# A change to a kernel

A Trainium2 kernel in raw Bass. Each change is traced through the code before it is run; then its result is given, and at the end why.

## The inputs

From the reference program:

~~~python
D_MODEL = 1024
BATCH = 1
SEQ = 1024
DEPTH = 1
DEC_BATCH = 1
DEC_SEQ = 512
PAST_LEN = 128
MLA_HEADS = 4
MLA_NOPE = 128
MLA_ROPE = 64
MLA_VDIM = 128
MLA_Q_LORA = 256
MLA_KV_LORA = 128
MLA_WIDTH = MLA_HEADS * MLA_VDIM
MLA_SCALE = (MLA_NOPE + MLA_ROPE) ** -0.5
ROPE_BASE = 10000.0
Q_BLOCK = 128
POOL_WINDOWS = (2, 4, 8, 16)
POOL_GROUPS = len(POOL_WINDOWS)
POOL_WIDTH = D_MODEL // 4
POOL_GROUP_DIM = POOL_WIDTH // POOL_GROUPS
GLA_HEADS = 4
GLA_WIDTH = D_MODEL // 4
GLA_KEY = GLA_WIDTH // 2
GLA_DK = GLA_KEY // GLA_HEADS
GLA_DV = GLA_WIDTH // GLA_HEADS
GLA_GATE_RANK = 16
GLA_GATE_NORM = 16.0
GLA_CHUNK = 64
MIX_WIDTH = MLA_WIDTH + POOL_WIDTH + GLA_WIDTH
NORM_EPS = 1e-6
IN_SIZES = (MLA_Q_LORA, MLA_KV_LORA, MLA_ROPE, MLA_WIDTH,
            POOL_WIDTH, POOL_WIDTH,
            GLA_KEY, GLA_KEY, GLA_WIDTH, GLA_GATE_RANK, GLA_GATE_RANK, GLA_WIDTH)
IN_COLS = sum(IN_SIZES)
IN_SPLITS = tuple(int(v) for v in np.cumsum(IN_SIZES)[:-1])
def setup_inputs(seed: int = 0) -> dict:
    key = jax.random.key(seed)
    ks = jax.random.split(key, 20)
    f32 = jnp.float32
    def nrm(k, shape, fan_in):
        return jax.random.normal(k, shape, f32) * (fan_in ** -0.5)
    def gain(k, shape):
        return 1.0 + 0.02 * jax.random.normal(k, shape, f32)
    return {
        "x_prompt": jax.random.normal(ks[0], (BATCH, SEQ, D_MODEL), f32),
        "x_sample": jax.random.normal(ks[1], (DEC_BATCH, DEC_SEQ, D_MODEL), f32),
        "norm_g": gain(ks[2], (DEPTH, D_MODEL)),
        "w_in": nrm(ks[3], (DEPTH, D_MODEL, IN_COLS), D_MODEL),
        "q_norm_g": gain(ks[4], (DEPTH, MLA_Q_LORA)),
        "w_uq": nrm(ks[5], (DEPTH, MLA_Q_LORA, MLA_HEADS * (MLA_NOPE + MLA_ROPE)), MLA_Q_LORA),
        "kv_norm_g": gain(ks[6], (DEPTH, MLA_KV_LORA)),
        "w_ukv": nrm(ks[7], (DEPTH, MLA_KV_LORA, MLA_HEADS * (MLA_NOPE + MLA_VDIM)), MLA_KV_LORA),
        "w_pool": nrm(ks[8], (DEPTH, POOL_GROUPS, POOL_GROUP_DIM, POOL_GROUP_DIM), POOL_GROUP_DIM),
        "pool_scale": gain(ks[9], (DEPTH, POOL_WIDTH)),
        "gk_up_fwd": nrm(ks[10], (DEPTH, GLA_GATE_RANK, GLA_KEY), GLA_GATE_RANK),
        "gk_bias_fwd": 0.1 * jax.random.normal(ks[11], (DEPTH, GLA_KEY), f32),
        "gk_up_bwd": nrm(ks[12], (DEPTH, GLA_GATE_RANK, GLA_KEY), GLA_GATE_RANK),
        "gk_bias_bwd": 0.1 * jax.random.normal(ks[13], (DEPTH, GLA_KEY), f32),
        "gla_norm_g": gain(ks[14], (DEPTH, GLA_DV)),
        "w_out": nrm(ks[15], (DEPTH, MIX_WIDTH, D_MODEL), MIX_WIDTH),
        "final_norm_g": gain(ks[16], (D_MODEL,)),
    }
def setup_inputs(seed=0):
    import zlib
    import numpy as np
    out = dict(_drawn_inputs(seed))
    spreads = {}
    factors = {'norm_g': 4.099,
     'q_norm_g': 34.569,
     'kv_norm_g': 31.957,
     'pool_scale': 85.51,
     'gk_up_fwd': 2.953,
     'gk_bias_fwd': 34.724,
     'gk_up_bwd': 2.968,
     'gk_bias_bwd': 35.704,
     'gla_norm_g': 200.0,
     'final_norm_g': 23.486}
    for name, (base, spread) in spreads.items():
        noise = np.random.default_rng([zlib.crc32(name.encode()), seed]).standard_normal(out[name].shape)
        drawn = base * np.exp(spread * noise) if base else spread * noise
        out[name] = __import__('jax').numpy.asarray(drawn.astype(out[name].dtype))
    for name, factor in factors.items():
        out[name] = (out[name] * factor).astype(out[name].dtype)
    return out
~~~

## The kernel

This version passes the check below. Parts that the changes do not touch are left out, as marked.

~~~python
from contextlib import ExitStack
from dataclasses import dataclass
import concourse.bass as bass
from concourse import mybir
F32 = mybir.dt.float32
F32R = mybir.dt.float32r
ALU = mybir.AluOpType
ACT = mybir.ActivationFunctionType
AX_X = mybir.AxisListType.X
P = 128
D_MODEL = 1024
SEQS = ((0, 1024), (1024, 512))
NT = 1536
TILES = NT // P
KT = D_MODEL // P
BLK = 512
TB = NT // BLK
EPS = 1e-6
Z_LR, Z_K, Z_Q, Z_V, Z_U, Z_CQ, Z_CKV = 0, 1, 2, 3, 5, 7, 9
# ... lines 20 to 23 left out
CHUNK = 64
CHUNKS = NT // CHUNK
FWD, BWD = 0, 1
HEADS = 4
GATE_RANK = 16
# ... lines 29 to 31 left out
AFTER_Z = Z_PLAIN * NT * 4
H_BYTES = KT * NT * 4
MLA_AT = AFTER_Z
MLA_BYTES = 4 * NT * 4
SBUF_BYTES = 212224
SUMS_AT = SBUF_BYTES - 2 * CHUNKS * (CHUNK + 1) * 4
class Region:
    def __init__(self, nc, at, end=SBUF_BYTES):
        self.nc, self.at, self.end = nc, at, end
# ... lines 41 to 45 left out
        at, self.at = self.at, self.at + -(-size // 32) * 32
        assert self.at <= self.end, (name, self.at, self.end)
        return self.nc.alloc_sbuf_tensor_at(name, shape, dtype, offset=self.base + at)
def product(nc, out, a_hi, a_lo, b_hi, b_lo, first=True, last=True):
# ... lines 50 to 61 left out
CKV_AT, CQ_AT = 13, 14
# ... lines 63 to 68 left out
HALF_ROPE = ROPE // 2
MLA_SCALE = (NOPE + ROPE) ** -0.5
SPLITS = (32, 16, 8, 4, 2, 1)
LEVELS = len(SPLITS) + 1
DIAGONAL = len(SPLITS)
DK, DV = 32, 64
ENDS = tuple(t0 // CHUNK for t0, _ in SEQS), tuple((t0 + n) // CHUNK - 1 for t0, n in SEQS)
GLA_Q_SCALE = DK ** -0.5
GATE_SCALE = 1.0 / 16.0
UNIT = 2 * P
# ... lines 79 to 94 left out
def phase_front(nc, cx, block, dram, gates_dram, mix_dram, k_rope_dram, rope_dram, h_hi, h_lo, z, psum, ident, sums, keep):
    with ExitStack() as mem:
        sem = cx.semaphore
        sb = Region(nc, AFTER_Z + 2 * H_BYTES, SUMS_AT)
# ... lines 99 to 102 left out
        state_at = sb.at
        state = sb("g_state", [P, 2, CHUNKS, DV])
        sb("z_state_pad", [P, P // 4])
        assert sb.at == keep.consts_at
        gate_up = sb("z_gate_up", [P, 2, P])
        w_pool = sb("g_w_pool", [P, 2, P])
        gate_bias = sb("z_gate_bias", [P, 2])
        pool_edge = sb("z_pool_edge", [P, 2, 2, POOL_PAD])
        pool_mean = sb("z_pool_mean", [P, 2])
        pool_scale = sb("g_pool_scale", [P, 2])
        head_ones = sb("g_head_ones", [P, 2])
        gla_gain = sb("g_gain", [P, 1])
# ... lines 115 to 121 stand in the diff
        scan_keep = over_state("z_scan_keep", [P, CHUNKS * (CHUNK + 1)])
# ... lines 123 to 129 stand in the diff
        norm = Region(nc, work_at, AFTER_Z)
        x_in = norm("n_x_in", [P, X_SLOTS, D_MODEL])
# ... lines 132 to 141 left out
        for slot in range(2):
            q_level.append(main(f"g_q_level{slot}", [P, len(SPLITS), UNIT]))
            k_level.append(main(f"g_k_level{slot}", [P, len(SPLITS), UNIT]))
        q_ends = main("g_q_ends", [P, 2, 2, UNIT])
        attn = main("g_attn", [P, 2, HEADS, CHUNK])
# ... lines 147 to 170 left out
                      for tb in range(TB)]
        rope_parts_free = (TB * 17, TB * 17 + 1, TB * 17 + 1)
# ... lines 173 to 179 stand in the diff
        half_set = sem("n_half_set")
        idle_set = sem("n_idle_set")
# ... lines 182 to 194 left out
        k_rope_stored = sem("z_k_rope_stored")
        early_loaded = sem("z_early_loaded")
        masks_loaded = sem("g_masks_loaded")
# ... lines 198 to 217 left out
        w_q_lo_ready = sem("p_w_q_lo_ready")
# ... lines 219 to 247 left out
        k_expo = sem("g_k_expo")
        k_exp_done = sem("g_k_exp_done")
        k_scaled = sem("g_k_scaled")
        k_mm = sem("g_k_mm")
# ... lines 252 to 258 left out
        ends_exp_done = sem("g_ends_exp_done")
        ends_ready = sem("g_ends_ready")
# ... lines 261 to 284 stand in the diff
            ap = ap[:, u * UNIT_CHUNKS:(u + 1) * UNIT_CHUNKS, shift:shift + CHUNK]
            return ap.rearrange("p c (n a h) -> p c n a h", a=2, h=h)[:, :, :, half, :]
        def bound(ap, u, h):
            ap = ap[:, u * UNIT_CHUNKS:(u + 1) * UNIT_CHUNKS, 0:CHUNK]
            ap = ap.rearrange("p c (n a h) -> p c n a h", a=2, h=h)[:, :, :, 1, 0:1]
            return ap.broadcast_to([P, UNIT_CHUNKS, CHUNK // (2 * h), h])
# ... lines 291 to 300 left out
        def _(sp):
# ... lines 302 to 305 left out
            def load_w(o):
                if o >= 2:
                    sp.wait_ge(w_lo_ready, 1 if o == 2 else o)
# ... lines 309 to 315 stand in the diff
            sp.dma_start(g_row[:, :], dram["norm_g"].partition_broadcast(P)).then_inc(g_loaded, 16)
# ... lines 317 to 327 left out
            sp.dma_start(head_ones[:, :], dram["head_ones"]).then_inc(early_loaded, 16)
            sp.dma_start(gla_gain[:, :], dram["gla_gain"]).then_inc(early_loaded, 16)
# ... lines 330 to 334 left out
            for o in range(3, Z_TILES):
                load_w(o)
                if o == 6:
                    sp.wait_ge(biased, 2 * TB)
                    sp.wait_ge(k_rope_stored, 16)
                    sp.dma_start(level_mask[:, :, :], dram["level_mask"].rearrange("p (l i) -> p l i", l=LEVELS))\
                      .then_inc(masks_loaded, 16)
# ... lines 342 to 351 left out
                if o == 15:
# ... lines 353 to 355 left out
                    sp.wait_ge(ends_exp_done, 2 * UNITS)
# ... lines 357 to 363 stand in the diff
                    sp.dma_start(k_raw[:, :], k_rope_dram[:, :]).then_inc(k_loaded, 16)
# ... lines 365 to 376 left out
        def _(act):
# ... lines 378 to 383 left out
            def take_hi(n):
                for half in range(2):
                    act.wait_ge(turned, 2 * n + half + 1)
                    nc.scalar.activation(h_hi[:, 4 * half:4 * half + 4, n * P:(n + 1) * P],
                                         psum[:, 6 + half, :].rearrange("p (k t) -> p k t", k=4),
                                         ACT.Copy).then_inc(hi_ready, 1)
            def split_hi(o):
# ... lines 391 to 393 left out
                nc.scalar.activation(w_hi[:, o % 2, :], raw_of(o)[:, :], ACT.Copy).then_inc(w_hi_ready, 1)
            def empty(i):
# ... lines 396 to 399 left out
                if o in GATES_AT:
# ... lines 401 to 405 left out
                    nc.scalar.activation(stage[:, g % 2, :], bank, ACT.Copy).then_inc(z_emptied, 1)
# ... lines 407 to 410 left out
                elif CKV_AT <= o < CKV_AT + 3:
# ... lines 412 to 418 left out
                    else:
                        nc.scalar.activation(keep.cq_hi[:, o - CQ_AT, t], bank, ACT.Copy,
                                             scale=q_gain[:, o - CQ_AT:o - CQ_AT + 1])
# ... lines 422 to 425 left out
                    nc.scalar.activation((squares_first if b < 2 else stage)[:, b % 2, :], bank, ACT.Square,
                                         scale=P ** -0.5 if o == CKV_AT else (2 * P) ** -0.5).then_inc(z_emptied, 1)
# ... lines 428 to 493 left out
            def decay_keys(n):
                tb = n % TB
                chunks = slice(tb * BLOCK_CHUNKS, (tb + 1) * BLOCK_CHUNKS)
                if n >= 2:
                    act.wait_ge(k_mm, n - 1)
# ... lines 499 to 503 left out
                nc.scalar.activation(k_decayed[:, n % 2, :].rearrange("p (c t) -> p c t", t=CHUNK), source,
                                     ACT.Exp, scale=GATE_SCALE).then_inc(k_exp_done, 1)
            def take_keys(n):
                act.wait_ge(k_mm, n + 1)
                nc.scalar.activation(k_turned[:, n, :, :], psum[:, 6 + n % 2, :].rearrange("p (a e) -> p a e", a=4),
                                     ACT.Copy).then_inc(k_taken, 1)
            def take_values(n):
                act.wait_ge(v_mm, n + 1)
                nc.scalar.activation(values[:, :, 2 * n * P:2 * (n + 1) * P].rearrange("p a (n e) -> p a n e", n=2),
                                     psum[:, 4 + n % 2, :].rearrange("p (n a e) -> p a n e", n=2, a=2),
                                     ACT.Copy).then_inc(v_taken, 1)
# ... lines 515 to 522 left out
            def exponentials(u):
                s = u % 2
                for g in range(GROUPS):
                    act.wait_ge(q_expo, GROUPS * u + g + 1)
                    nc.scalar.activation(q_level[s][:, group(g), :], q_level[s][:, group(g), :], ACT.Exp, scale=GATE_SCALE)\
                      .then_inc(q_exp_done, 1)
                    act.wait_ge(key_expo, GROUPS * u + g + 1)
                    nc.scalar.activation(k_level[s][:, group(g), :], k_level[s][:, group(g), :], ACT.Exp, scale=GATE_SCALE)\
                      .then_inc(key_exp_done, 1)
            def end_exponentials(u):
                s, chunks = u % 2, slice(u * UNIT_CHUNKS, (u + 1) * UNIT_CHUNKS)
                act.wait_ge(ends_expo, u + 1)
                nc.scalar.activation(q_ends[:, s, 0, :].rearrange("p (c t) -> p c t", t=CHUNK), sums[FWD][:, chunks, 1:],
# ... lines 536 to 576 stand in the diff
            split_hi(0)
# ... lines 578 to 590 left out
            def follow(p):
                t, at = p // 3, p % 3
# ... lines 593 to 608 stand in the diff
            for i in range(EARLY, BLOCKS):
# ... lines 610 to 630 left out
                if i == 18:
                    take_keys(4)
                    take_keys(5)
                    take_values(4)
# ... lines 635 to 641 stand in the diff
                    take_w_v()
# ... lines 643 to 673 left out
        def _(pool):
            def invert_root(n):
                pool.wait_ge(squares_done, n + 1)
                nc.gpsimd.tensor_tensor(rstd[:, n:n + 1], mean_sq[:, n:n + 1], eps[:, :], ALU.add).then_inc(eps_added, 1)
# ... lines 678 to 689 left out
            def key_exponents(u):
# ... lines 691 to 696 left out
                for g in range(GROUPS):
                    for n in range(IN_GROUP * g, IN_GROUP * (g + 1)):
                        h = SPLITS[n]
                        nc.gpsimd.tensor_tensor(to(k_level[u % 2], n, h, 0), bound(sums[FWD], u, h),
                                                part(sums[FWD], u, h, 0, 1), ALU.subtract)
# ... lines 702 to 704 left out
            def weight_keys(u):
                for g in range(GROUPS):
                    pool.wait_ge(key_exp_done, GROUPS * u + g + 1)
# ... lines 708 to 719 stand in the diff
            for n in range(TILES):
# ... lines 721 to 749 left out
            key_exponents(0)
# ... lines 751 to 769 stand in the diff
                pool.wait_ge(mean_ready, n + 1)
                nc.gpsimd.tensor_scalar(of[:, :], of[:, :], EPS, None, ALU.add).then_inc(root_step, 1)
                pool.wait_ge(root_step, 2 * n + 1)
                nc.gpsimd.tensor_tensor(of[:, :], of[:, :], minus_half[:, :].broadcast_to([P, TILES]), ALU.pow)\
# ... lines 774 to 785 stand in the diff
            pool.wait_ge(ckv_hi_ready, 1)
# ... lines 787 to 792 left out
            nc.gpsimd.tensor_scalar(keep.q_scale[:, :], rstd[:, :], MLA_SCALE, None, ALU.mult).then_inc(root_step, 1)
# ... lines 794 to 796 left out
        def _(dve):
            def normalise(n):
                dve.wait_ge(rstd_ready, n + 1)
                nc.vector.scalar_tensor_tensor(out=x_norm[:, n % 2, :], in0=x_in[:, n % X_SLOTS, :],
                                               scalar=rstd[:, n:n + 1], in1=g_row[:, :],
                                               op0=ALU.mult, op1=ALU.mult).then_inc(norm_ready, 1)
# ... lines 803 to 808 left out
            def add_bias(n):
                d, tb = n // TB, n % TB
                dve.wait_ge(gate_mm, n + 1)
                nc.vector.tensor_scalar(log_gate[:, d, tb * BLK:(tb + 1) * BLK], psum[:, 6 + n % 2, :],
                                        gate_bias[:, d:d + 1], None, ALU.add).then_inc(biased, 1)
            def add_up_gates(d):
# ... lines 815 to 823 left out
                nc.vector.tensor_tensor_scan(flat, scan_keep[:, :], flat, 0.0, ALU.mult, ALU.add).then_inc(log_step, 1)
            def key_decays(n):
                chunks = slice(n * BLOCK_CHUNKS, (n + 1) * BLOCK_CHUNKS)
                if n >= 2:
                    dve.wait_ge(k_mm, n - 1)
                nc.vector.tensor_tensor(k_decayed[:, n % 2, :].rearrange("p (c t) -> p c t", t=CHUNK),
                                        sums[FWD][:, chunks, CHUNK:].broadcast_to([P, BLOCK_CHUNKS, CHUNK]),
                                        sums[FWD][:, chunks, 1:], ALU.subtract).then_inc(k_expo, 1)
# ... lines 832 to 836 left out
            def pool_windows(u):
# ... lines 838 to 841 left out
                rows = upper if u == 0 else slice(0, P)
# ... lines 843 to 868 left out
            def weight_queries(u):
                if u % 2 == 0:
                    dve.wait_ge(z_emptied, 6 * TB + u // 2 + 1)
                for g in range(GROUPS):
                    dve.wait_ge(q_exp_done, GROUPS * u + g + 1)
                    nc.vector.scalar_tensor_tensor(
                        out=q_level[u % 2][:, group(g), :], in0=q_level[u % 2][:, group(g), :], scalar=0.5,
                        in1=q[:, unit_tokens(u)].unsqueeze(1).broadcast_to([P, IN_GROUP, UNIT]),
                        op0=ALU.mult, op1=ALU.mult).then_inc(q_ready, 1)
            def end_exponents(u):
                s, chunks = u % 2, slice(u * UNIT_CHUNKS, (u + 1) * UNIT_CHUNKS)
# ... lines 880 to 886 stand in the diff
            def weight_ends(u):
                s = u % 2
                dve.wait_ge(ends_exp_done, 2 * u + 2)
                nc.vector.scalar_tensor_tensor(
                    out=q_ends[:, s, :, :], in0=q_ends[:, s, :, :], scalar=0.5,
                    in1=q[:, unit_tokens(u)].unsqueeze(1).broadcast_to([P, 2, UNIT]),
                    op0=ALU.mult, op1=ALU.mult).then_inc(ends_ready, 1)
            def scan_states(d):
                dve.wait_ge(kv_mm, TB * (d + 1))
                if d == FWD:
                    dve.wait_ge(decay_ready, 2)
                counts = [n // CHUNK for _, n in (SEQS if d == FWD else SEQS[::-1])]
                done = CHUNKS * d
                last = [0, 0]
                for n in range(max(counts)):
                    for run, count in enumerate(counts):
# ... lines 903 to 910 left out
                        else:
                            dve.wait_ge(state_step, last[run])
                            ins = nc.vector.scalar_tensor_tensor(out=state[:, d, at, :], in0=state[:, d, at - 1, :],
                                                                 scalar=decay[:, d, at:at + 1], in1=added,
                                                                 op0=ALU.mult, op1=ALU.add)
# ... lines 916 to 918 left out
            def choose(t):
                if t == 0:
                    dve.wait_ge(masks_loaded, 16 * MASKS)
                dve.wait_ge(top_copied, t + 1)
                for n in range(1, LEVELS):
                    if n > 1:
                        dve.wait_ge(attn_step, STEPS_IN_MASK * t + n - 1)
                    nc.vector.copy_predicated(
# ... lines 927 to 937 stand in the diff
            for n in range(TILES):
# ... lines 939 to 946 left out
            add_up_gates(FWD)
# ... lines 948 to 955 left out
            scan_states(FWD)
# ... lines 957 to 959 left out
            for t in range(TILES):
# ... lines 961 to 965 left out
                if t % 2 == 1 and u + 2 < UNITS:
# ... lines 967 to 974 stand in the diff
                                        keep.w_q_hi[:, :, :, :].bitcast(F32), ALU.subtract).then_inc(w_q_lo_ready, 1)
            def split_cq(m):
# ... lines 977 to 979 left out
                nc.vector.scalar_tensor_tensor(out=keep.cq_lo[:, n, t], in0=psum[:, bank_of(i), :], scalar=q_gain[:, n:n + 1],
                                               in1=keep.cq_hi[:, n, t].bitcast(F32), op0=ALU.mult, op1=ALU.subtract)\
                  .then_inc(cq_lo_ready, 1)
            def normalise_kv():
                dve.wait_ge(kv_rows_mm, 1)
                nc.vector.scalar_tensor_tensor(out=ckv[:, :].rearrange("p (a t) -> p a t", a=TB),
                                               in0=ckv[:, :].rearrange("p (a t) -> p a t", a=TB), scalar=kv_gain[:, 0:1],
                                               in1=psum[:, 4:7, :], op0=ALU.mult, op1=ALU.mult).then_inc(ckv_ready, 1)
            def weight_k():
# ... lines 989 to 991 left out
                nc.vector.tensor_tensor(k_swapped[:, :], k_swapped[:, :], sin[0:ROPE, :], ALU.mult).then_inc(k_step, 1)
                nc.vector.tensor_tensor(k_raw[:, :], k_raw[:, :], cos[0:ROPE, :], ALU.mult).then_inc(k_step, 1)
            def turn_k():
                dve.wait_ge(k_step, 2)
                for n, op in enumerate((ALU.subtract, ALU.add)):
                    rows = slice(n * HALF_ROPE, (n + 1) * HALF_ROPE)
                    nc.vector.tensor_tensor(k_swapped[rows, :], k_raw[rows, :], k_swapped[rows, :], op).then_inc(k_step, 1)
# ... lines 999 to 1004 left out
            def rotate(tb):
# ... lines 1006 to 1009 left out
                for part, (half, table) in zip(parts, ((one, cos), (two, sin), (two, cos), (one, sin))):
                    nc.vector.tensor_tensor(part[:, :], half, table[:, t], ALU.mult).then_inc(rope_step, 1)
                for n, op in enumerate((ALU.subtract, ALU.add)):
                    dve.wait_ge(rope_step, 4 * tb + 2 * n + 2)
                    nc.vector.tensor_tensor(parts[2 * n][:, :], parts[2 * n][:, :], parts[2 * n + 1][:, :], op).then_inc(rope_turned, 1)
            def split_rope(tb):
                parts, split = rope_parts[tb], rope_split[tb]
                for n in range(2):
# ... lines 1018 to 1026 stand in the diff
            split_cq(3)
            weight_k()
# ... lines 1029 to 1039 left out
        def _(pe):
            def turn(n):
                pe.wait_ge(norm_ready, n + 1)
                for half in range(2):
                    if n:
                        pe.wait_ge(lo_ready, 2 * n - 1 + half)
                    for k in range(4):
                        mm = nc.tensor.transpose(psum[:, 6 + half, k * P:(k + 1) * P],
                                                 x_norm[:, n % 2, (4 * half + k) * P:(4 * half + k + 1) * P],
                                                 ident[:, :])
                    mm.then_inc(turned, 1)
            def project(i, first, last):
# ... lines 1052 to 1059 left out
                for k in range(first, last):
                    c = slice(k * P, (k + 1) * P)
                    mm = product(nc, psum[:, bank_of(i), :], w_hi[:, o % 2, c], w_lo[:, o % 2, c],
                                 h_hi[:, k, t], h_lo[:, k, t], k == 0, k == KT - 1)
                if last == KT:
                    mm.then_inc(z_done, 1)
            def make_gates(n):
                d, tb = n // TB, n % TB
                rows = slice(4 * GATE_RANK, 6 * GATE_RANK)
# ... lines 1069 to 1076 left out
            def turn_values(n):
# ... lines 1078 to 1081 left out
                for a in range(4):
                    t = (2 * n + a // 2) * P
                    mm = nc.tensor.transpose(psum[:, 4 + n % 2, a * P:(a + 1) * P], z[:, Z_V + a % 2, t:t + P], ident[:, :])
                mm.then_inc(v_mm, 1)
            def turn_keys(n):
# ... lines 1087 to 1091 left out
                for a in range(4):
                    mm = nc.tensor.transpose(psum[:, 6 + n % 2, a * P:(a + 1) * P], k_decayed[:, n % 2, a * P:(a + 1) * P],
                                             ident[:, :])
                mm.then_inc(k_mm, 1)
            def pool_heads(b):
# ... lines 1097 to 1101 left out
                for m in range(2):
                    mm = nc.tensor.matmul(psum[:, 2 + m, :], w_pool[:, m, :], z[:, Z_U + m, b * BLK:(b + 1) * BLK],
                                          start=True, stop=True)
                mm.then_inc(pool_mm, 1)
            def add_up(n):
# ... lines 1107 to 1111 left out
                if n == TB:
                    pe.wait_ge(state_step, CHUNKS)
                pe.wait_ge(k_taken, n + 1)
                for a in range(4):
                    t = 4 * tb + a
                    for head in range(HEADS):
                        cols = slice(DK * head, DK * (head + 1))
                        for half in range(2):
                            rows = slice(CHUNK * half, CHUNK * (half + 1))
                            at = (t % 8) * DV
                            mm = nc.tensor.matmul(psum[cols, 2 + 2 * (t // 8) + half, at:at + DV],
                                                  k_turned[rows, n, a, cols],
                                                  values[rows, head // 2, t * P + (head % 2) * DV:t * P + (head % 2 + 1) * DV],
                                                  start=True, stop=True, skip_group_check=True)
                mm.then_inc(kv_mm, 1)
            def compare(t):
                u, s = t // 2, (t // 2) % 2
                if t == 0:
# ... lines 1130 to 1139 stand in the diff
                    for head in range(HEADS):
                        rows = slice(DK * head, DK * (head + 1))
                        for half in range(2):
                            at = (t % 2) * P + half * CHUNK
                            if n < DIAGONAL:
                                keys, moving = k_level[s][rows, n, at:at + CHUNK], q_level[s][rows, n, at:at + CHUNK]
                            else:
                                c = slice(u * UNIT + at, u * UNIT + at + CHUNK)
                                keys, moving = k[rows, c], q[rows, c]
                            mm = nc.tensor.matmul(psum[CHUNK * half:CHUNK * (half + 1), 2 + head, n * CHUNK:(n + 1) * CHUNK],
# ... lines 1150 to 1211 stand in the diff
                                          skip_group_check=True)
                mm.then_inc(sq_mm, 1)
            def make_w_q():
                pe.wait_ge(mla_weights_loaded, 48)
                for h in range(HEADS):
                    for n in range(2):
                        at = (2 * h + n) % 4 * P
                        mm = nc.tensor.matmul(psum[:, 4 + h // 2, at:at + P], w_uq_t[:, h, n, :], w_uk_t[:, h, :],
                                              start=True, stop=True)
                mm.then_inc(w_q_mm, 1)
            def turn_to_bank(source):
                for t in range(TILES):
                    mm = nc.tensor.transpose(psum[:, 4 + t // 4, (t % 4) * P:(t % 4 + 1) * P], source[:, t * P:(t + 1) * P],
                                             ident[:, :])
                return mm
            def rope_queries(tb):
# ... lines 1228 to 1236 left out
                for n in range(2):
                    for c in range(2):
                        mm = product(nc, psum[:, bank + n, :], w_rope_hi[:, n, c, :], w_rope_lo[:, n, c, :],
                                     keep.cq_hi[:, c, t], keep.cq_lo[:, c, t], c == 0, c == 1)
                mm.then_inc(rope_mm, 1)
            def prepare_attention(i, half):
                if (i, half) == (W_Q_BLOCK, 0):
                    make_w_q()
                if half and SQUARES_AT < i <= SQUARES_AT + SQUARES:
# ... lines 1246 to 1252 stand in the diff
                    turn_to_bank(ckv).then_inc(tokens_mm, 1)
                if (i, half) in ROPE_AT:
                    rope_queries(ROPE_AT[i, half])
            def mixing(i, half):
# ... lines 1257 to 1287 left out
                        turn_values(2 * (i - 16) + 1)
# ... lines 1289 to 1300 stand in the diff
                t = slice(tb * BLK + part * UNIT, tb * BLK + (part + 1) * UNIT)
                pe.wait_ge(w_lo_ready, o + 1)
                pe.wait_ge(lo_ready, 8 * tb + 4 * part + 4)
                for k in range(KT):
                    c = slice(k * P, (k + 1) * P)
                    mm = product(nc, psum[:, i, part * UNIT:(part + 1) * UNIT], w_hi[:, o, c], w_lo[:, o, c],
                                 h_hi[:, k, t], h_lo[:, k, t], k == 0, k == KT - 1)
                if part:
                    mm.then_inc(z_done, 1)
# ... lines 1310 to 1375 left out
        self.mixed = high("mla_mixed", [P, HEADS, NT])
# ... lines 1377 to 1399 left out
QUERY_TILES = [(f + n, f, count) for f, count in SEQ_TILES for n in range(count)]
STEPS = HEADS * TILES
SLOTS = 3
PAIR = 2 * P
# ... lines 1404 to 1428 left out
def phase_mla_attend(nc, cx, block, front, rope_dram, gates_dram, mix_dram, w_out_dram, w_out_loaded, gate_loaded, mix_loaded, psum,
                     ident, keep):
    with ExitStack() as mem:
        sem = cx.semaphore
        sb = keep.attend
# ... lines 1434 to 1640 left out
            def output(p):
                h = p // (2 * TB)
                pe.wait_ge(share_ready, 2 * p + 2)
                pe.wait_ge(latent_lo_ready, p + 1)
                for n in range(2):
                    nc.tensor.transpose(psum[:, 6 + p % 2, PAIR + n * P:PAIR + (n + 1) * P],
                                        share[:, 2 * p + n:2 * p + n + 1].broadcast_to([P, P]), ident[:, :])
                product(nc, psum[:, 6 + p % 2, :PAIR], keep.w_v_hi[:, h * P:(h + 1) * P], keep.w_v_lo[:, h * P:(h + 1) * P],
                        latent_hi[:, p % 2, :], latent_lo[:, p % 2, :]).then_inc(output_done, 1)
# ... lines 1650 to 1674 left out
        sem = cx.semaphore
# ... lines 1676 to 1683 left out
        mix = [keep.mix_first, over_turned("o_mix_second", [P, 4, P])]
        y = over_turned("o_y", [P, 2, D_MODEL])
        squares = over_turned("o_squares", [P, 2, D_MODEL])
# ... lines 1687 to 1689 left out
        minus_half = over_turned("o_minus_half", [P, 1])
# ... lines 1691 to 1897 left out
        psum = whole.enter_context(nc.psum_tensor("psum", [P, 8, BLK], F32))
        ident = Region(nc, SBUF_BYTES, SBUF_BYTES + P * 4)("ident", [P, P])
# ... lines 1900 to 1931 left out
        u, rows = g // 2, slice(64 * (g % 2), 64 * (g % 2) + 64)
# ... lines 1933 to 1957 left out
    for tile, start, end, at in IN_COLUMNS:
# ... lines 1959 to 1963 left out
        at = 64 * (g % 2)
# ... lines 1965 to 1975 left out
        "gla_gain": np.tile(inp["gla_norm_g"][0], 2)[:, None],
# ... lines 1977 to 2002 left out
~~~

## The check

Each version is built for the chip and then run in the instruction-level simulator with its race detector on. The run must end, and the outputs must be finite and agree with the reference within bounds. A version can fail by a data race, a semaphore race, a deadlock, NaN or inf, wrong values, a read of memory that it has not written, or a refusal by the build. The simulator fills memory that was never written with NaN and refuses most reads of bytes that still belong to an earlier tile. The race detector takes semaphore waits and drains, with what follows from them, as order. Queue order serves between TensorE's matmuls and transposes, except in the row-tile case below; on another engine it does not order a compute instruction's write after an earlier compute instruction's read, whatever the distance. It also counts as data races, when nothing orders them, two engines on one PSUM bank and 32-partition quadrant, reads included; two matmuls from different row tiles of one tiling mode into one bank and quadrant; and two Pool instructions in which different Q7 cores both read or both write the same 16 partitions, the cores being counted from each operand's start partition. A wait on an engine's compute instruction covers its earlier compute instructions. Most reads of SBUF or PSUM bytes last written under another tensor's name are refused, padding included.

## Change 1, to the kernel above

~~~diff
--- before.py
+++ after.py
@@ -115,7 +115,7 @@
         decay = sb("g_decay", [P, 2, CHUNKS])
         mean_sq = sb("n_mean_sq", [P, TILES])
         rstd = sb("n_rstd", [P, TILES])
-        stats = sb("g_stats", [P, 16])
+        stats = sb("g_stats", [P, 2, HEADS])
         minus_half = sb("n_minus_half", [P, 1])
         eps = sb("n_eps", [P, 1])
         over_state = Region(nc, state_at, state_at + 2 * DV * CHUNKS * 4 + P)
@@ -123,7 +123,8 @@
         soft_second = over_state("z_soft_second", [P, NT])
         w_second = Region(nc, state_at + CHUNKS * (CHUNK + 1) * 4, state_at + 2 * DV * CHUNKS * 4)("z_w_raw_second", [P, D_MODEL])
         over_lr = Region(nc, Z_LR * NT * 4, (Z_LR + 1) * NT * 4)
-        q_states = over_lr("g_q_states", [P, 2, HEADS, P])
+        o_rows = over_lr("g_o_rows", [P, 2, HEADS, DV])
+        o_squares = over_lr("g_o_squares", [P, HEADS, DV])
         level_mask = over_lr("g_level_mask", [P, LEVELS, CHUNK])
         k_decayed = Region(nc, Z_LR * NT * 4, (Z_LR + 1) * NT * 4)("g_k_decayed", [P, 2, BLK])
         work_at = Z_U * NT * 4
@@ -173,7 +174,6 @@
         q, k = z[:, Z_Q, :], z[:, Z_K, :]
         idle = Region(nc, Z_V * NT * 4, (Z_V + 1) * NT * 4)("z_idle", [P, BLK], F32R)
         values = z[:, Z_V:Z_V + 2, :]
-        squares = z[:, Z_K:Z_K + 2, :]
         x_loaded = [sem(f"n_x_loaded{s}") for s in range(X_SLOTS)]
         g_loaded = sem("n_g_loaded")
         ident_loaded = sem("n_ident_loaded")
@@ -261,24 +261,21 @@
         key_expo = sem("g_key_expo")
         key_exp_done = sem("g_key_exp_done")
         k_ready = sem("g_k_ready")
-        q_states_ready = sem("g_q_states_ready")
-        states_cleared = sem("g_states_cleared")
         attn_mm = sem("g_attn_mm")
         top_copied = sem("g_top_copied")
         attn_step = sem("g_attn_step")
         o_mm = sem("g_o_mm")
-        sq_taken = sem("g_sq_taken")
+        o_squared = sem("g_o_squared")
+        o_step = sem("g_o_step")
+        o_inverted = sem("g_o_inverted")
+        o_scaled = sem("g_o_scaled")
+        o_turned = sem("g_o_turned")
         o_taken = sem("g_o_taken")
-        stats_mm = sem("g_stats_mm")
-        stats_taken = sem("g_stats_taken")
-        stats_eps = sem("g_stats_eps")
-        stats_ready = sem("g_stats_ready")
-        stats_spread = sem("g_stats_spread")
-        spread_mm = sem("g_spread_mm")
         mixed = sem("g_mixed")
         EARLY_CONSTS, MASKS = 8, 1
         STEPS_IN_MASK = LEVELS - 1
         KEEP_STEPS = 2
+        O_STEPS = 2
         def raw_of(o):
             return w_second if o == 1 else w_first
         def part(ap, u, h, half, shift):
@@ -309,7 +306,7 @@
                 sp.dma_start(raw_of(o)[:, :], dram["w_z"][ORDER[o], :, :]).then_inc(w_loaded[int(o == 1)], 16)
             def store_mix(b):
                 t = slice(b * BLK, (b + 1) * BLK)
-                sp.wait_ge(mixed, b + 1)
+                sp.wait_ge(mixed, 2 * b + 2)
                 sp.dma_start(mix_dram[0:2, :, t].rearrange("a p t -> p a t"), values[:, :, t]).then_inc(mix_stored, 16)
             load_x(0)
             sp.dma_start(ident[:, :], dram["ident"]).then_inc(ident_loaded, 16)
@@ -357,7 +354,7 @@
                     sp.dma_start(cos[:, :], dram["rope_cos"]).then_inc(tables_loaded, 16)
                     sp.dma_start(sin[:, :], dram["rope_sin"]).then_inc(tables_loaded, 16)
                 if o == 16:
-                    sp.wait_ge(spread_mm, TB)
+                    sp.wait_ge(o_mm, TILES)
                     sp.wait_ge(k_rope_stored, 16)
                     sp.dma_start(k_swapped[0:HALF_ROPE, :], k_rope_dram[HALF_ROPE:ROPE, :]).then_inc(k_loaded, 16)
                     sp.dma_start(k_swapped[HALF_ROPE:ROPE, :], k_rope_dram[0:HALF_ROPE, :]).then_inc(k_loaded, 16)
@@ -536,41 +533,25 @@
                                      ACT.Exp, scale=GATE_SCALE).then_inc(ends_exp_done, 1)
                 nc.scalar.activation(q_ends[:, s, 1, :], q_ends[:, s, 1, :], ACT.Exp, scale=GATE_SCALE)\
                   .then_inc(ends_exp_done, 1)
-            def spread_states(t):
-                act.wait_ge(ends_ready, t // 2 + 1)
-                if t == 0:
-                    act.wait_ge(states_cleared, 1)
-                else:
-                    act.wait_ge(o_mm, t)
-                for head in range(HEADS):
-                    rows = slice(DK * head, DK * (head + 1))
-                    nc.scalar.activation(q_states[rows, :, head, :], q_ends[rows, (t // 2) % 2, :, (t % 2) * P:(t % 2 + 1) * P],
-                                         ACT.Copy).then_inc(q_states_ready, 1)
             def copy_top(t):
                 act.wait_ge(attn_mm, t + 1)
                 if t >= 2:
                     act.wait_ge(o_mm, t - 1)
                 nc.scalar.activation(attn[:, t % 2, :, :], psum[:, 2:2 + HEADS, 0:CHUNK], ACT.Copy).then_inc(top_copied, 1)
+            def take_rows(t):
+                act.wait_ge(o_mm, t + 1)
+                if t >= 2:
+                    act.wait_ge(o_turned, t - 1)
+                nc.scalar.activation(o_rows[:, t % 2, :, :], psum[:, 2:2 + HEADS, LEVELS * CHUNK:], ACT.Copy).then_inc(o_taken, 1)
+                act.wait_ge(o_taken, t + 1)
+                if t >= 1:
+                    act.wait_ge(o_step, O_STEPS * t - 1)
+                nc.scalar.activation(o_squares[:, :, :], o_rows[:, t % 2, :, :], ACT.Square, scale=DV ** -0.5).then_inc(o_squared, 1)
             def take_outputs(b):
-                t = slice(b * BLK, (b + 1) * BLK)
-                act.wait_ge(o_mm, 4 * b + 4)
-                for half in range(2):
-                    o = psum[:, 6 + half, :].rearrange("p (a n i) -> p a n i", a=2, n=4)
-                    nc.scalar.activation(
-                        squares[:, :, t].rearrange("p a (n h i) -> p a n h i", n=4, h=2)[:, :, :, half, :], o,
-                        ACT.Square, scale=DV ** -0.5).then_inc(sq_taken, 1)
-                    nc.scalar.activation(
-                        values[:, :, t].rearrange("p a (n h i) -> p a n h i", n=4, h=2)[:, :, :, half, :], o,
-                        ACT.Copy, scale=gla_gain[:, 0:1]).then_inc(o_taken, 1)
-            def take_stats(b):
-                act.wait_ge(stats_mm, b + 1)
-                nc.scalar.activation(stats[:, :], psum[:, 2, 448:464], ACT.Copy).then_inc(stats_taken, 1)
-            def spread_stats(b):
-                t = slice(b * BLK, (b + 1) * BLK)
-                act.wait_ge(stats_ready, b + 1)
-                nc.scalar.activation(squares[:, :, t].rearrange("p a (n e) -> p a n e", e=DV),
-                                     stats[:, :].rearrange("p (a n) -> p a n", a=2).unsqueeze(3).broadcast_to([P, 2, 8, DV]),
-                                     ACT.Copy).then_inc(stats_spread, 1)
+                act.wait_ge(o_turned, 4 * b + 4)
+                for a in range(2):
+                    nc.scalar.activation(values[:, a, b * BLK:(b + 1) * BLK], psum[:, 6 + a, :], ACT.Copy, scale=gla_gain[:, 0:1])\
+                      .then_inc(mixed, 1)
             square(0)
             square(1)
             take_hi(0)
@@ -593,16 +574,12 @@
                 if at == 0:
                     if t < TILES:
                         copy_top(t)
-                    if t % 4 == 2 and 4 < t < TILES + 4:
-                        spread_stats(t // 4 - 1)
                     if t % 2 == 1 and t + 1 < TILES:
                         end_exponentials(t // 2 + 1)
                 if at == 2:
-                    if 0 < t < TILES:
-                        spread_states(t)
-                    if t % 4 == 1 and 4 < t < TILES + 4:
-                        take_stats(t // 4 - 1)
-                    if t % 4 == 0 and 0 < t <= TILES:
+                    if t < TILES:
+                        take_rows(t)
+                    if t % 4 == 1 and 1 < t < TILES + 2:
                         take_outputs(t // 4 - 1)
                     if t % 2 == 1 and t // 2 + 2 < UNITS:
                         exponentials(t // 2 + 2)
@@ -635,7 +612,6 @@
                     take_values(5)
                 if i == 20:
                     end_exponentials(0)
-                    spread_states(0)
                 if i == 21:
                     exponentials(1)
                 if i == 40:
@@ -708,12 +684,10 @@
                     nc.gpsimd.tensor_tensor(k_level[u % 2][:, group(g), :], k_level[u % 2][:, group(g), :],
                                             k[:, unit_tokens(u)].unsqueeze(1).broadcast_to([P, IN_GROUP, UNIT]),
                                             ALU.mult).then_inc(k_ready, 1)
-            def invert_stats(b):
-                pool.wait_ge(stats_taken, b + 1)
-                nc.gpsimd.tensor_scalar(stats[:, :], stats[:, :], EPS, None, ALU.add).then_inc(stats_eps, 1)
-                pool.wait_ge(stats_eps, b + 1)
-                nc.gpsimd.tensor_tensor(stats[:, :], stats[:, :], minus_half[:, :].broadcast_to([P, 16]),
-                                        ALU.pow).then_inc(stats_ready, 1)
+            def invert_rows(t):
+                pool.wait_ge(o_step, O_STEPS * (t + 1))
+                nc.gpsimd.tensor_tensor(stats[:, t % 2, :], stats[:, t % 2, :], minus_half[:, :].broadcast_to([P, HEADS]),
+                                        ALU.pow).then_inc(o_inverted, 1)
             nc.gpsimd.memset(minus_half[:, :], -0.5).then_inc(half_set, 1)
             nc.gpsimd.memset(eps[:, :], EPS).then_inc(half_set, 1)
             pool.wait_ge(half_set, 2)
@@ -751,19 +725,16 @@
             weight_decayed(4)
             weight_decayed(5)
             split_lo(7)
-            pool.wait_ge(k_mm, 2 * TB)
-            pool.wait_ge(masks_loaded, 16)
-            nc.gpsimd.memset(q_states[:, :, :, :], 0.0).then_inc(states_cleared, 1)
             weight_keys(0)
             key_exponents(1)
             split_lo(8)
             weight_keys(1)
             for u in range(2, UNITS):
                 key_exponents(u)
-                if u == 4:
-                    invert_stats(0)
+                invert_rows(2 * u - 4)
                 weight_keys(u)
                 split_lo(u + 7)
+                invert_rows(2 * u - 3)
             def subtract(out, whole, high):
                 return nc.gpsimd.tensor_tensor(out, whole, high.bitcast(F32), ALU.subtract)
             def invert_means(of, n):
@@ -774,12 +745,14 @@
                   .then_inc(root_step, 1)
             pool.wait_ge(biased, 2 * TB)
             nc.gpsimd.memset(ones[:, :], 1.0).then_inc(ones_set, 1)
-            invert_stats(1)
+            invert_rows(8)
             split_lo(13)
+            invert_rows(9)
+            invert_rows(10)
             split_lo(14)
+            invert_rows(11)
             pool.wait_ge(w_v_hi_ready, 1)
             subtract(keep.w_v_lo[:, :], w_v[:, :], keep.w_v_hi[:, :]).then_inc(w_v_lo_ready, 1)
-            invert_stats(2)
             split_lo(15)
             invert_means(mean_sq, 0)
             split_lo(16)
@@ -880,7 +853,7 @@
                 if u == 0:
                     dve.wait_ge(kv_mm, 2 * TB)
                 if u >= 2:
-                    dve.wait_ge(q_states_ready, 2 * HEADS * (u - 1))
+                    dve.wait_ge(o_mm, 2 * u - 2)
                 nc.vector.tensor_tensor(q_ends[:, s, 1, :].rearrange("p (c t) -> p c t", t=CHUNK),
                                         sums[BWD][:, chunks, CHUNK:].broadcast_to([P, UNIT_CHUNKS, CHUNK]),
                                         sums[BWD][:, chunks, :CHUNK], ALU.subtract).then_inc(ends_expo, 1)
@@ -927,11 +900,17 @@
                         attn[:, t % 2, :, :],
                         level_mask[:, n, :].bitcast(mybir.dt.int32).unsqueeze(1).broadcast_to([P, HEADS, CHUNK]),
                         psum[:, 2:2 + HEADS, n * CHUNK:(n + 1) * CHUNK]).then_inc(attn_step, 1)
-            def mix(b):
-                t = slice(b * BLK, (b + 1) * BLK)
-                dve.wait_ge(spread_mm, b + 1)
-                dve.wait_ge(o_taken, 2 * b + 2)
-                nc.vector.tensor_tensor(values[:, :, t], values[:, :, t], psum[:, 4:6, :], ALU.mult).then_inc(mixed, 1)
+            def sum_rows(t):
+                of_tile = stats[:, t % 2, :]
+                dve.wait_ge(o_squared, t + 1)
+                nc.vector.tensor_reduce(of_tile, o_squares[:, :, :], AX_X, ALU.add).then_inc(o_step, 1)
+                dve.wait_ge(o_step, O_STEPS * t + 1)
+                nc.vector.tensor_scalar(of_tile, of_tile, EPS, None, ALU.add).then_inc(o_step, 1)
+            def scale_rows(t):
+                rows = o_rows[:, t % 2, :, :]
+                dve.wait_ge(o_inverted, t + 1)
+                nc.vector.tensor_tensor(rows, rows, stats[:, t % 2, :].unsqueeze(2).broadcast_to([P, HEADS, DV]), ALU.mult)\
+                  .then_inc(o_scaled, 1)
             nc.vector.memset(idle[:, :].bitcast(F32), 0.0).then_inc(idle_set, 1)
             dve.wait_ge(g_loaded, 16)
             normalise(0)
@@ -967,8 +946,9 @@
                     query_exponents(u + 2)
                 if t % 2 == 1 and u + 1 < UNITS:
                     weight_ends(u + 1)
-                if t % 4 == 2 and t > 4:
-                    mix(t // 4 - 1)
+                if t:
+                    scale_rows(t - 1)
+                sum_rows(t)
             def split_w_q():
                 dve.wait_ge(w_q_hi_ready, 1)
                 nc.vector.tensor_tensor(keep.w_q_lo[:, :, :, :], psum[:, 4:6, :].rearrange("p a (h k c) -> p (a h) k c", k=2, c=P),
@@ -1018,9 +998,9 @@
                     dve.wait_ge(rope_hi, 2 * tb + n + 1)
                     nc.vector.tensor_tensor(split[2 * n][:, :], parts[2 * n][:, :], split[2 * n + 1][:, :].bitcast(F32),
                                             ALU.subtract).then_inc(rope_lo, 1)
+            scale_rows(TILES - 1)
             split_w_q()
             split_cq(0)
-            mix(TB - 1)
             split_cq(1)
             split_cq(2)
             normalise_kv()
@@ -1130,10 +1110,7 @@
                     pe.wait_ge(state_step, 2 * CHUNKS)
                 else:
                     pe.wait_ge(attn_step, STEPS_IN_MASK * t)
-                if t % 4 == 2 and t > 4:
-                    pe.wait_ge(stats_taken, t // 4)
-                if t % 4 == 3 and t > 4:
-                    pe.wait_ge(mixed, t // 4)
+                    pe.wait_ge(o_taken, t)
                 pe.wait_ge(q_ready, GROUPS * u + GROUPS)
                 pe.wait_ge(k_ready, GROUPS * u + GROUPS)
                 for n in range(LEVELS):
@@ -1150,62 +1127,51 @@
                                                   keys, moving, start=True, stop=True, skip_group_check=True)
                 mm.then_inc(attn_mm, 1)
             def output(t):
-                b = t // 4
+                slot = (t // 2) % 2
                 pe.wait_ge(attn_step, STEPS_IN_MASK * (t + 1))
-                pe.wait_ge(q_states_ready, HEADS * (t + 1))
+                pe.wait_ge(ends_ready, t // 2 + 1)
                 if t == 0:
                     pe.wait_ge(state_step, 2 * CHUNKS)
+                fresh = {(head, half) for head in range(HEADS) for half in range(2)}
+                def row_out(head, half):
+                    return psum[CHUNK * half:CHUNK * (half + 1), 2 + head, LEVELS * CHUNK:]
+                for d in range(2):
+                    for head in range(HEADS):
+                        rows = slice(DK * head, DK * (head + 1))
+                        for half in range(2):
+                            c = 2 * t + half
+                            if c in ENDS[d]:
+                                continue
+                            at = c - 1 if d == FWD else CHUNKS - 2 - c
+                            moment = (t % 2) * P + half * CHUNK
+                            nc.tensor.matmul(row_out(head, half), q_ends[rows, slot, d, moment:moment + CHUNK], state[rows, d, at, :],
+                                             start=(head, half) in fresh, stop=False, skip_group_check=True)
+                            fresh.discard((head, half))
+                for head in range(HEADS):
+                    for half in range(2):
+                        rows = slice(CHUNK * half, CHUNK * (half + 1))
+                        mm = nc.tensor.matmul(row_out(head, half), attn[rows, t % 2, head, :],
+                                              values[rows, head // 2, t * P + (head % 2) * DV:t * P + (head % 2 + 1) * DV],
+                                              start=(head, half) in fresh, stop=True, skip_group_check=True)
+                mm.then_inc(o_mm, 1)
+            def turn_rows(t):
+                pe.wait_ge(o_scaled, t + 1)
+                if t == 0:
                     pe.wait_ge(k_taken, 2 * TB)
                 elif t % 4 == 0:
-                    pe.wait_ge(o_taken, 2 * b)
-                for half in range(2):
-                    c = 2 * t + half
-                    first = True
-                    for d in range(2):
-                        if c in ENDS[d]:
-                            continue
-                        at = c - 1 if d == FWD else CHUNKS - 2 - c
-                        for head in range(HEADS):
-                            cols = slice((head // 2) * 256 + (t % 4) * CHUNK, (head // 2) * 256 + (t % 4 + 1) * CHUNK)
-                            nc.tensor.matmul(psum[64 * (head % 2):64 * (head % 2) + 64, 6 + half, cols],
-                                             state[:, d, at, :], q_states[:, d, head, half * CHUNK:(half + 1) * CHUNK],
-                                             start=first and head < 2, stop=False, skip_group_check=True)
-                        first = False
-                for head in range(HEADS):
-                    cols = slice((head // 2) * 256 + (t % 4) * CHUNK, (head // 2) * 256 + (t % 4 + 1) * CHUNK)
-                    for half in range(2):
-                        rows = slice(CHUNK * half, CHUNK * (half + 1))
-                        mm = nc.tensor.matmul(psum[64 * (head % 2):64 * (head % 2) + 64, 6 + half, cols],
-                                              values[rows, head // 2, t * P + (head % 2) * DV:t * P + (head % 2 + 1) * DV],
-                                              attn[rows, t % 2, head, :], start=False, stop=True, skip_group_check=True)
-                mm.then_inc(o_mm, 1)
-            def sum_squares(b):
-                pe.wait_ge(sq_taken, 2 * b + 2)
-                pe.wait_ge(attn_step, STEPS_IN_MASK * min(4 * b + 6, TILES))
-                for tt in range(4):
-                    for pair in range(2):
-                        n = pair * 4 + tt
-                        mm = nc.tensor.matmul(psum[:, 2, 448 + 2 * n:450 + 2 * n], squares[:, pair, (4 * b + tt) * P:(4 * b + tt + 1) * P],
-                                              head_ones[:, :], start=True, stop=True, skip_group_check=True)
-                mm.then_inc(stats_mm, 1)
-            def spread(b):
-                pe.wait_ge(stats_spread, b + 1)
-                pe.wait_ge(attn_step, STEPS_IN_MASK * min(4 * b + 7, TILES))
-                if b == TB - 1:
-                    pe.wait_ge(w_q_lo_ready, 1)
-                for pair in range(2):
-                    for tt in range(4):
-                        mm = nc.tensor.transpose(psum[:, 4 + pair, tt * P:(tt + 1) * P],
-                                                 squares[:, pair, (4 * b + tt) * P:(4 * b + tt + 1) * P], ident[:, :])
-                mm.then_inc(spread_mm, 1)
+                    pe.wait_ge(mixed, t // 2)
+                for a in range(2):
+                    mm = nc.tensor.transpose(psum[:, 6 + a, (t % 4) * P:(t % 4 + 1) * P],
+                                             o_rows[:, t % 2, 2 * a:2 * a + 2, :].rearrange("p h e -> p (h e)"), ident[:, :])
+                mm.then_inc(o_turned, 1)
             def sum_latent_squares(b):
                 pe.wait_ge(z_emptied, SQUARES_AT + b + 1)
                 bank, tb = 3 if b < TB else 7, b % TB
                 if b == 0:
                     pe.wait_ge(ones_set, 1)
-                    pe.wait_ge(attn_step, STEPS_IN_MASK * TILES)
+                    pe.wait_ge(o_taken, TILES)
                 if b == TB:
-                    pe.wait_ge(o_taken, 2 * TB)
+                    pe.wait_ge(mixed, 2 * TB)
                 for a in range(4):
                     mm = nc.tensor.matmul(psum[:, bank, 4 * tb + a:4 * tb + a + 1], (squares_first if b < 2 else stage)[:, b % 2, a * P:(a + 1) * P],
                                           ones[:, :], start=(b in (0, TB) and a == 0), stop=(b in (TB - 1, SQUARES - 1) and a == 3),
@@ -1246,7 +1212,7 @@
                     sum_latent_squares(i - 1 - SQUARES_AT)
                 if (i, half) == (KV_ROWS_BLOCK, 0):
                     pe.wait_ge(kv_rows_ready, 1)
-                    pe.wait_ge(mixed, TB)
+                    pe.wait_ge(mixed, 2 * TB)
                     turn_to_bank(kv_rows).then_inc(kv_rows_mm, 1)
                 if (i, half) == (TOKENS_BLOCK, 1):
                     pe.wait_ge(ckv_ready, 1)
@@ -1289,12 +1255,11 @@
                 p = gla_point(i, half)
                 if p >= 0 and p % 3 == 0 and p // 3 < TILES:
                     compare(p // 3)
-                if p >= 3 and p % 3 == 0 and p // 3 <= TILES:
-                    output(p // 3 - 1)
-                if p >= 17 and (p - 17) % 12 == 0 and (p - 17) // 12 < TB:
-                    sum_squares((p - 17) // 12)
-                if p >= 20 and (p - 20) % 12 == 0 and (p - 20) // 12 < TB:
-                    spread((p - 20) // 12)
+                if p >= 2 and p % 3 == 2 and p // 3 < TILES + 2:
+                    if p // 3 >= 2:
+                        turn_rows(p // 3 - 2)
+                    if p // 3 < TILES:
+                        output(p // 3)
             def project_early(j):
                 o, tb, part = j % 2, j // 4, j // 2 % 2
                 i = 2 * tb + o
~~~

### Trace

1. The diff, hunk by hunk.
 - `stats` becomes [P, 2, HEADS]: 32 bytes instead of 64.
 - In `over_lr`, `q_states` goes. `o_rows` [P,2,4,64] and `o_squares` [P,4,64] come in ahead of `level_mask`.
 - `squares` (over Z_K and Z_Q) goes.
 - Semaphores: the stats, spread and `q_states` ones go; `o_squared`, `o_step`, `o_inverted`, `o_scaled`, `o_turned` come. `mixed` now counts 2 per block.
 - SP: `store_mix` waits `mixed` 2b+2; the `k_swapped` loads wait `o_mm` 12.
 - ACT: `take_rows` and a new `take_outputs` replace the spread and stats helpers, with new schedule points.
 - Pool: `invert_rows` replaces `invert_stats`; the `q_states` memset and its two waits go.
 - DVE: `end_exponents` waits `o_mm`; `sum_rows` and `scale_rows` replace `mix`.
 - PE: `compare` waits `o_taken`; `output` writes banks 2-5, columns 448-511; `turn_rows` writes banks 6-7; later waits are renamed and `mixing` is re-pointed.

2. Layout of `over_lr`. `Region(nc, Z_LR * NT * 4, ...)` starts at byte 0 of the z area, since Z_LR is 0.
 - Before: `q_states` is 2·4·128·4 = 4096 bytes, so `level_mask` (7·64·4 = 1792) sits at 4096-5888.
 - After: `o_rows` is 2·4·64·4 = 2048, at 0-2048; `o_squares` is 1024, at 2048-3072; `level_mask` is at 3072-4864.
 - The limit is 6144, so it fits, and every start is a multiple of 32.
 - The next line is `k_decayed = Region(nc, Z_LR * NT * 4, ...)("g_k_decayed", [P, 2, BLK])`: 2·512·4 = 4096 bytes from the same start, 0-4096.
 - So `level_mask` now shares 3072-4096 with slot 1 of `k_decayed`, where before it began exactly at its end. Question: does anything order the mask load against the decayed keys?

3. The mask load. At `o == 6` SP runs `sp.wait_ge(biased, 2 * TB)`, `sp.wait_ge(k_rope_stored, 16)`, then the `level_mask` DMA. Those waits cover the earlier contents of Z_LR (gate inputs and rope keys). Neither says anything about `k_decayed`, which is written later, from gate sums that come after `biased`.
 - DVE `key_decays(n)` writes `k_decayed[:, n % 2, :]`. Its only wait is `if n >= 2: dve.wait_ge(k_mm, n - 1)`. For n = 1 there is none; for n = 3 and 5 it waits for transposes, not for the mask.
 - The consumer of `masks_loaded` on DVE is `choose(0)`, after `scan_states(FWD)`, hence after FWD decayed keys and their states. The Pool wait on `masks_loaded` was removed, and it stood after `k_mm` 6 anyway.
 - On n = 1, partitions 0-127, bytes 3072-4096: DVE writes, ACT rewrites in place with Exp, PE transposes. The DMA writes the same bytes, with no chain from its completion to the DVE write.
 - In the other direction, SP's `load_w(6)` waits only `w_lo_ready` 6, a weight split, and `biased` precedes the scan that makes `sums`. No chain runs from `k_mm` to the DMA.
 The two writes are unordered: a write-write data race on SBUF.

4. Could left-out lines order them? The load block and `key_decays` are printed whole. Suppose an unseen DVE wait put the DMA first: the key writes would then replace four of the mask's 28 64-byte quarter-rows, and `choose` would read bytes last written as `g_k_decayed`, which is refused. Suppose the DMA fell between write and transpose: the transpose would read mask bytes. Only a DMA after `k_mm` 6 works, and SP has no such wait. The fault therefore survives either placement, and the first conflict is the second of the two writes.

5. `o_rows` and `o_squares` against `k_decayed`. `take_rows(0)` waits `o_mm` 1. That increment sits on a matmul issued after `output(0)` waited `state_step` 48. The states need `kv_mm` 6, which needs `k_taken` and so all `k_mm`. Closed by `pe.wait_ge(state_step, 2 * CHUNKS)`. The dropped memset is not missed: every element of `o_rows` is written by the copy.

6. PSUM groups in `output`. `row_out(head, half)` is bank 2+head, partitions 64·half to +64: one group per bank and quadrant pair. For t = 0, chunk 0 is in `ENDS[0]`, so `fresh` lets the d = 1 matmul start that group. For c = 15 (t = 7), FWD starts and BWD is skipped. The Trainium skill's PSUM page says a `first_mm` clears bits over the bank and the written quadrants; no other group is open there, and `compare` columns keep their data. State matmuls use row tile 32·head only. The `attn` matmuls are a 64-row mode with one row tile per half, so no two row tiles of one mode share a bank and quadrant.

7. Readers of banks 2-5. `output(t)` waits all `choose(t)` steps. `compare(t+1)` waits `o_taken` t+1, so ACT's read is over. `copy_top` follows `attn_mm`. For `make_w_q` on banks 4-5, the position of `W_Q_BLOCK` is left out; it would need `o_taken` 12 through `sum_latent_squares(0)` or `turn_rows(11)`. That stays open and is only possible.

8. Slot reuse. `take_rows(2)` waits `o_turned` 1, so slot 0 has been transposed. `o_squares` at t = 1 waits `o_step` 1, the reduce of t = 0. `stats` slot t%2 at t = 2: `sum_rows(2)` follows `scale_rows(1)` on DVE, whose wait `o_inverted` 2 covers Pool. The read of slot 0 by `scale_rows(0)` precedes `sum_rows(2)`'s write, with PE `turn_rows(0)` waiting `o_scaled` 1, ACT `take_rows(2)` waiting `o_turned` 1, then `o_squared` 3. That closes by semaphores. Banks 6-7 at t = 4 wait `mixed` 2, t = 8 wait 4: matches two increments per block.

9. Progress. DVE trip t waits Pool `invert_rows(t-1)`. For t = 2 that stands behind `weight_keys(2)` and `split_lo(9)`. `exponentials(2)` at p = 5 needs `query_exponents(2)` from DVE trip 1, which precedes `scale_rows(0)`. `key_exponents(3)`, needed by ACT at p = 11, already stood behind `split_lo(9)`; the new chain (`choose(3)`, then `output(3)`) bites at the same point p = 11. For t = 10 the same holds with `split_lo(13)` at p = 35, four weights and twelve blocks later. `take_outputs(2)` at p = 41 and `turn_rows(11)` at p = 41 pair up. No cycle in the printed lines.

10. Values. The transpose puts head%2 and feature on partitions and tokens on columns, bank 6+a for the head pair; `take_outputs` writes the same layout as before, with gain per partition. Square scale DV**-0.5 and EPS are kept. All operands are legal: Pool touches SBUF only.

11. Weighing. The output path closes; the `W_Q_BLOCK` question is only possible. The certain fault is earlier: `level_mask` slid from byte 4096 to 3072, into `k_decayed` slot 1, while its DMA waits only `biased` and `k_rope_stored`. The second unordered write meets the race detector before any refused read. Forecast: a data race in SBUF between the mask load and the decayed keys.

Verdict before the run: it fails with a data race (chance of passing: 4 in 100).

### Result

The version failed with a data race.

~~~text
RaceCondition: Single-core race (core 0)
WRITE(g_k_decayed_134) without proper synchronization with prior op WRITE(g_level_mask_133) that updates g_masks_loaded to 16, but this WRITE only waited on g_masks_loaded >= 0. The prior op is SDMA packets on HWDGE queue of SP (qSPDynamicHW) engines 0,1,2,3,4,5,6,7,8,9,10,11,12,13,14,15 (#30 on engine 0).
Prior Instruction I-238 :  SP DMACopy wait:S[z_k_rope_stored]>=16 out=[dt.float32@g_level_mask_133_set:[[448, 128], [1, 448]]] in=[dt.float32@in_level_mask_dram_set:[[448, 128], [1, 448]]] queue=qSPDynamicHW mode=Copy oob_is_err=True cce_op=AluOpType.bypass single_packet=False ant_dge_precooked=True  update:S[g_masks_loaded]+=16
Current Instruction I-1344 : DVE TensorTensor out=[dt.float32@g_k_decayed_134_set+512:[[1024, 128], [1, 512]]] in=[dt.float32@gate_sums0_53_set+584:[[1560, 128], [65, 8], [0, 64]], dt.float32@gate_sums0_53_set+521:[[1560, 128], [65, 8], [1, 64]]] op=AluOpType.subtract  update:S[g_k_expo]++1
~~~

## Trying a fix

Steps 2 and 3 of the trace found this. The prior op is I-238, the SP mask load that raises `g_masks_loaded` to 16; the current op is I-1344, whose output `g_k_decayed_134_set+512` is slot 1, written by `key_decays(1)`. `level_mask` must again start at byte 4096, behind both slots.

~~~diff
--- before.py
+++ after.py
@@ -126,4 +126,5 @@
         o_rows = over_lr("g_o_rows", [P, 2, HEADS, DV])
         o_squares = over_lr("g_o_squares", [P, HEADS, DV])
+        over_lr("g_level_mask_pad", [P, 2 * P])
         level_mask = over_lr("g_level_mask", [P, LEVELS, CHUNK])
         k_decayed = Region(nc, Z_LR * NT * 4, (Z_LR + 1) * NT * 4)("g_k_decayed", [P, 2, BLK])
~~~

The pad takes 2 * 128 * 4 = 1024 bytes, so `level_mask` lies at 4096 to 5888 as before the change, inside 6144 and clear of `k_decayed`. Nothing reads or writes the pad, and no semaphore count moves. The remaining risk is a fault that this race hid: `make_w_q` writing banks 4 and 5 while `take_rows(11)` reads them, or a left-out tensor over the bytes of `o_rows`. Neither is shown by a printed line, so passing is likelier. Chance of passing: 77 in 100.

The patched version passed the check.

The run confirms that moving `level_mask` behind both slots removes the race, and that neither suspected fault stops the check; the patched version was not run on a chip. The patch cures the fault and adds no order, giving up 1024 spare bytes. The forecast's "Nothing reads or writes the pad" holds for its name only: slot 1 of `k_decayed` uses those bytes. Both risks named there guessed at left-out lines.

## Why change 1 failed

The message and the check give the rule: a DMA's write and an engine's write of the same bytes must be ordered by semaphore waits or drains, directly or through what follows from them. Before the change, placement protected these lines: `q_states` filled exactly the bytes of `k_decayed`. The dropped Pool wait on `masks_loaded` never guarded them.

A chip could be harmed: per the Trainium skill's architecture page, engines run in parallel and only semaphores order them. If the DMA lands first, the decayed keys overwrite the start of the mask (not run).

The trace in hindsight. The trace's forecast was right, and steps 2 and 3 decided it.

Step 4 is false in "replace four of the mask's 28 64-byte quarter-rows". The mask is 7 rows of 256 bytes, and the overlap is 1024 bytes, which is the first four of its seven rows.

Step 3 is also false in "for n = 3 and 5 it waits for transposes", said of DVE's `key_decays`. That helper takes chunks 8n to 8n + 8 of 24, so it serves only n = 0 to 2. For later n the ACT helper `decay_keys`, which takes n modulo `TB`, carries the same `k_mm` wait, so the conclusion stands.

Step 3's "`load_w(6)` waits only `w_lo_ready` 6" holds: the helper's wait is printed with the kernel and its load in the diff. Step 7 left `make_w_q` open over left-out lines. The patched version has those same lines, so its pass settles that doubt for the check, and likewise the progress argued in step 9.

To carry over. When a buffer placed by a running offset is replaced by smaller ones, recompute the start of every later buffer in that region, and compare it with any other tensor laid over the same bytes from a fixed address.
